# A change to a kernel

A Trainium2 kernel in raw Bass. Each change is traced through the code before it is run; then its result is given, and at the end why.

## The inputs

From the reference program:

~~~python
D_MODEL = 1024
BATCH = 1
SEQ = 256
DEPTH = 1
N_MIXERS = 4
HEAD_DIM = 64
N_Q_HEADS = D_MODEL // HEAD_DIM
N_KV_HEADS = 4
GQA_GROUP = N_Q_HEADS // N_KV_HEADS
ATTN_Q_DIM = N_Q_HEADS * HEAD_DIM
ATTN_KV_DIM = N_KV_HEADS * HEAD_DIM
ATTN_IN_DIM = ATTN_Q_DIM + 2 * ATTN_KV_DIM
SWA_WINDOW = 128
SWA_BLOCK = 128
MOBA_BLOCK = 256
MOBA_TOP_K = 3
MOBA_Q_CHUNK = 64
GLA_HEADS = 4
GLA_KEY_DIM = D_MODEL // (2 * GLA_HEADS)
GLA_VAL_DIM = D_MODEL // GLA_HEADS
GLA_GATE_RANK = 16
GLA_GATE_TEMP = 16.0
GLA_IN_DIM = 2 * GLA_HEADS * GLA_KEY_DIM + 2 * GLA_HEADS * GLA_VAL_DIM + GLA_GATE_RANK
HGRN_EXPAND = 128
HGRN_HEADS = D_MODEL // HGRN_EXPAND
HGRN_KEY_DIM = HGRN_EXPAND
HGRN_VAL_DIM = D_MODEL // HGRN_HEADS
HGRN_IN_DIM = 4 * D_MODEL
LIN_CHUNK = 64
D_FF = ((8 * D_MODEL + 3 * 256 - 1) // (3 * 256)) * 256
RMS_EPS = 1e-6
DEPTH_2 = 2
N_EVEN = (DEPTH_2 + 1) // 2
N_ODD = DEPTH_2 // 2
A_WIDTH = D_MODEL // 2
A_HEADS = 4
A_HEAD_DIM = A_WIDTH // A_HEADS
C_NOPE = 64
def setup_inputs(seed=0):
    out = dict(first_inputs(seed))
    for name, value in second_inputs(seed + 1).items():
        if name != "x":
            out[name + "_2"] = value
    return out
def setup_inputs(seed=0):
    import zlib
    import numpy as np
    out = dict(_drawn_inputs(seed))
    spreads = {}
    factors = {'norm_mix': 3.932,
     'norm_ffn': 3.049,
     'ab_norm_2': 3.131,
     'ab_head_g_2': 8.0,
     'ab_v_g_2': 6.694,
     'ab_bs_2': 6.406,
     'c_norm_2': 8.0,
     'c_q_g_2': 8.0,
     'c_kv_g_2': 8.0,
     'ffn_norm_2': 2.67,
     'final_norm_2': 2.84}
    for name, (base, spread) in spreads.items():
        noise = np.random.default_rng([zlib.crc32(name.encode()), seed]).standard_normal(out[name].shape)
        drawn = base * np.exp(spread * noise) if base else spread * noise
        out[name] = __import__('jax').numpy.asarray(drawn.astype(out[name].dtype))
    for name, factor in factors.items():
        out[name] = (out[name] * factor).astype(out[name].dtype)
    return out
~~~

## The kernel

This version passes the check below. Parts that the changes do not touch are left out, as marked.

~~~python
import math
from contextlib import ExitStack
import concourse.bass as bass
from concourse import mybir
F32 = mybir.dt.float32
F32R = mybir.dt.float32r
I32 = mybir.dt.int32
ALU = mybir.AluOpType
ACT = mybir.ActivationFunctionType
AX = mybir.AxisListType.X
P = 128
SEQ = 256
NT = SEQ // P
DM = 1024
KT = DM // P
# ... lines 16 to 21 left out
CW = 256
N1 = FF1 // CW
N2 = FF2 // CW
AH, AD = 4, 128
AW = AH * AD
BG = 4
# ... lines 28 to 30 left out
QL, KVL = 384, 256
# ... lines 32 to 37 left out
SLOTS = 4
# ... lines 39 to 41 left out
        self.index, self.slot, self.use, self.prev, self.shape = index, slot, use, prev, shape
def weight_schedule():
    uses = {s: [] for s in range(SLOTS)}
    count = [0]
    cycle = list(range(SLOTS))
    at = [0]
    sched = {}
    def add(phase, shape, slot=None):
        if slot is None:
            slot = cycle[at[0] % SLOTS]
            at[0] += 1
        c = count[0]
        count[0] += 1
        prev = uses[slot][-1] if uses[slot] else None
        sched.setdefault(phase, []).append(Chunk(c, slot, len(uses[slot]), prev, shape))
        uses[slot].append(c)
    for _ in range(6):
        add("swa_in", (KT, CW))
    for _ in range(4):
        add("swa_out", (2, DM))
    up, spare, gate, down = [cycle[(at[0] + i) % SLOTS] for i in range(SLOTS)]
    add("ffn1", (KT, CW), up)
    add("ffn1", (KT, CW), spare)
    for _ in range(N1 - 2):
        add("ffn1", (KT, CW), gate)
        add("ffn1", (2, DM), down)
        add("ffn1", (KT, CW), up)
    add("ffn1", (KT, CW), gate)
    add("ffn1", (KT, CW), up)
    add("ffn1", (2, DM), down)
    add("ffn1", (2, DM), spare)
    cycle[:] = gate, up, spare, down
    at[0] = 0
# ... lines 75 to 81 stand in the diff
        add(phase, (KT, CW))
        add(phase, (KT, CW))
        for _ in range(N2 - 2):
            add(phase, (2, DM))
            add(phase, (KT, CW))
# ... lines 87 to 89 left out
    for n in (KVL + CR, KVL + CR, QL, QL):
        add("c_in", (KT // 2, n))
# ... lines 92 to 99 left out
def build(nc, t_in, out):
    sched, n_chunks, plain_slot = weight_schedule()
    order = [c for phase in sched.values() for c in phase]
    ctx = ExitStack()
    with ctx:
        def sb(name, shape, dt=F32):
            return ctx.enter_context(nc.sbuf_tensor(name, shape, dt))
        w_raw = [sb(f"w_raw{s}", [P, SLOT]) for s in range(SLOTS)]
        w_hi = [sb(f"w_hi{s}", [P, SLOT], F32R) for s in range(SLOTS)]
        w_lo = [sb(f"w_lo{s}", [P, SLOT], F32R) for s in range(SLOTS)]
# ... lines 110 to 114 left out
        xT_hi = sb("xT_hi", [P, NT, KT, P], F32R)
# ... lines 116 to 183 left out
        ab_v1 = take(P, NT, AH, AD + 1)
        ab_u = take(P, BG, SEQ)
        ab_vb = take(P, NT, BG * P)
# ... lines 187 to 207 left out
        ab_rc = take(P, NT)
        uT_hi = w_hi[plain_slot][:].rearrange("p (t k c) -> p t k c", t=NT, k=KT)
        uT_lo = w_lo[plain_slot][:].rearrange("p (t k c) -> p t k c", t=NT, k=KT)
# ... lines 211 to 251 left out
        psum = ctx.enter_context(nc.psum_tensor("bank", [P, 8, 512], F32))
        bank = [psum[:, i] for i in range(8)]
        S = {n: ctx.enter_context(nc.semaphore(n)) for n in (
            "hi_done lo_done mm_done acc_done head_loaded head_hi head_lo x0_loaded x1_loaded sinks_loaded small_loaded ws_loaded pos_loaded "
            "gain_loaded cgain_loaded consts_ready dist_step "
            "resid_ready ssq_ready rstd_ready xn_ready t_psum xTh_ready xTl_ready "
            "params_psum params_ready wsT_psum wsT_ready rope_angle rope_ready "
            "act_chain dve_chain pool_chain ab_uh ab_ul ab_r2_ready ab_rc_ready ab_diag_ready ab_R_psum ab_scaled "
# ... lines 260 to 274 left out
        loaded = [ctx.enter_context(nc.semaphore(f"slot{s}_loaded")) for s in range(SLOTS)]
        block = ctx.enter_context(nc.Block())
        ffn_phases = ("ffn2a", "ffn2b")
        AB_OUT_ORDER = (2, 3, 0, 1)
        ab_slot = (4, 5, 6, 7, 0, 1, 2, 3)
        AB_BANK = (4, 5, 6, 7, 0, 1, 2, 3, 4, 6, 7, 6, 7)
# ... lines 281 to 338 left out
        def _(sp):
# ... lines 340 to 352 left out
            def load(ch, src, it=0, stride=0):
                if ch.prev is not None:
                    sp.wait_ge(S["lo_done"], ch.prev + 1 + it * stride)
                sp.dma_start(view(w_raw, ch), src).then_inc(loaded[ch.slot], 16)
            def cols(w, at, n):
                return w.rearrange("(k p) c -> p k c", p=P)[:, :, at:at + n]
# ... lines 359 to 363 left out
            for i, ch in zip((5, 4, 0, 1, 2, 3), sched["swa_in"]):
                if ch.index == 0:
                    for q, done in enumerate((S["head_loaded"], S["head1_loaded"], S["head2_loaded"], loaded[ch.slot])):
                        k = slice(2 * q, 2 * q + 2)
                        sp.dma_start(view(w_raw, ch)[:, k], cols(w, i * CW, CW)[:, k]).then_inc(done, 16)
                    sp.dma_start(x_res[:, 1], t_in["x"][0, P:SEQ]).then_inc(S["x1_loaded"], 16)
                    continue
                if ch.index == SLOTS:
                    small_inputs()
                load(ch, cols(w, i * CW, CW))
            w = by_rows(t_in["swa_w_out"][0])
            for i, ch in enumerate(sched["swa_out"]):
                load(ch, w[:, i])
            gu, dn = by_cols(t_in["ffn_w_gate_up"][0]), by_rows(t_in["ffn_w_down"][0])
            c = sched["ffn1"]
            load(c[0], gu[:, :, 0])
            load(c[1], gu[:, :, N1])
            load(c[2], gu[:, :, 1])
            load(c[3], dn[:, 0])
            load(c[4], gu[:, :, N1 + 1])
            with sp.Fori(0, N1 - 3) as it:
                load(c[5], gu[:, :, it + 2], it, 3)
                load(c[6], dn[:, it + 1], it, 3)
                load(c[7], gu[:, :, it + (N1 + 2)], it, 3)
            load(c[-4], gu[:, :, N1 - 1])
            load(c[-3], gu[:, :, 2 * N1 - 1])
            load(c[-2], dn[:, N1 - 2])
# ... lines 391 to 399 stand in the diff
                load(ch, w[:, i])
            def squared_relu(layer):
                c = sched[ffn_phases[layer]]
                w1, w2 = by_cols(t_in["ffn_w1_2"][layer]), by_rows(t_in["ffn_w2_2"][layer])
                load(c[0], w1[:, :, 0])
                load(c[1], w1[:, :, 1])
                with sp.Fori(0, N2 // 2 - 1) as it:
                    load(c[2], w2[:, 2 * it], it, 4)
                    load(c[3], w1[:, :, 2 * it + 2], it, 4)
                    load(c[4], w2[:, 2 * it + 1], it, 4)
                    load(c[5], w1[:, :, 2 * it + 3], it, 4)
                load(c[-2], w2[:, N2 - 2])
                load(c[-1], w2[:, N2 - 1])
            squared_relu(0)
            w = t_in["c_w_in_2"][0]
            for i, ch in enumerate(sched["c_in"]):
                at, half = ((QL, KVL + CR), (0, QL))[i // 2], slice(4 * (i % 2), 4 * (i % 2) + 4)
                load(ch, cols(w, *at)[:, half])
            for i, ch in enumerate(sched["c_ukv"]):
                load(ch, cols(t_in["c_w_ukv_2"][0], i * DM, DM))
            for i, ch in enumerate(sched["c_uq"]):
                load(ch, cols(t_in["c_w_uq_2"][0], i * 4 * CD, 4 * CD))
            w = by_rows(t_in["c_w_out_2"][0])
            for i, ch in enumerate(sched["c_out"]):
                load(ch, w[:, i])
# ... lines 425 to 434 left out
        def _(pool):
# ... lines 436 to 443 left out
            def norm(*order):
# ... lines 445 to 456 left out
            pool.affine_select(out=sel[:], in_=sel[:], compare_op=ALU.not_equal, fill=1.0, base=0,
                               pattern=[[-1, AH], [0, P]], channel_multiplier=1).then_inc(S["consts_ready"], 1)
# ... lines 459 to 465 left out
            def next_gain(n):
                pool.wait_ge(S["xn_ready"], xn_turn(n, 1, 1))
                pool.wait_ge(S["gain_loaded"], 16 * (n + 1))
                load_gain(n + 2)
# ... lines 470 to 494 left out
            for t in range(NT):
# ... lines 496 to 498 left out
                pool.tensor_tensor(ab_rc[:, t:t + 1], ab_me[:, t:t + 1], minus_half[:, 0:1], ALU.pow).then_inc(S["ab_rc_ready"], 1)
            next_gain(2)
            next_gain(3)
            pool.wait_ge(S["mm_done"], sched["ab_in"][3].index + 1)
            pool.memset(ab_pad[:, :, 0:2], 0.0)
            pool.memset(ab_pad[:, :, 2 + SEQ:PADW], 0.0)
            pool.memset(ab_v1[:, :, :, AD:AD + 1], 1.0).then_inc(S["pads_ready"], 1)
# ... lines 506 to 522 left out
            masks(2)
            masks(3)
            pool.wait_ge(S["vn_ready"], 1)
            for p in range(2):
                group_rstd("h_sumsq", "h_rstd", p + 1, slice(4 * p, 4 * p + 4))
# ... lines 528 to 534 stand in the diff
                step(pool.tensor_scalar(c_ev[:, t:t + 1], c_var[:, t:t + 1], EPS, 0.0, ALU.mult, ALU.add))
                pool.tensor_tensor(c_r[:, t:t + 1], c_var[:, t:t + 1], minus_half[:, 0:1], ALU.pow).then_inc(S["c_var_ready"], 1)
            for i, (t, j) in enumerate(LATENTS):
# ... lines 538 to 543 stand in the diff
                    pool.wait_ge(S["c_R_psum"], n)
                pool.tensor_copy(c_rdx, c_rden[:, :, 4 * n:4 * n + 4].unsqueeze(3).broadcast_to([P, NT, 4, CV])).then_inc(S["c_rdx_ready"], 1)
            norm((7, 0), (7, 1))
        @block.scalar
        def _(act):
# ... lines 549 to 555 left out
            def high(ch, it=0, stride=0):
                act.wait_ge(loaded[ch.slot], 16 * (ch.use + 1) + it * (16 if stride else 0))
                if ch.prev is not None:
                    act.wait_ge(S["mm_done"], ch.prev + 1 + it * stride)
                act.activation(view(w_hi, ch), view(w_raw, ch), ACT.Copy).then_inc(S["hi_done"], 1)
            def high_half(ch, half):
                if half == 0:
                    act.wait_ge(loaded[ch.slot], 16 * (ch.use + 1))
                    act.wait_ge(S["mm_done"], ch.prev + 1)
                ins = act.activation(view(w_hi, ch)[:, half], view(w_raw, ch)[:, half], ACT.Copy)
# ... lines 566 to 587 left out
            def transposed_high(n, t, halves=(0, 1)):
                for half in halves:
                    act.wait_ge(S["t_psum"], 4 * n + 2 * t + half + 1)
                    act.activation(xT_hi[:, t, 4 * half:4 * half + 4, :].rearrange("p k c -> p (k c)"),
                                   bank[2 * t + half][:], ACT.Copy).then_inc(S["xTh_ready"], 1)
# ... lines 593 to 603 left out
            def scaled_high(t, q):
                act.wait_ge(*quarter("head_t", "t_psum", t, q))
                for i in range(2):
                    k = 2 * q + i
                    last = act.activation(xT_hi[:, t, k, :], quarter_bank(q)[:, i * P:(i + 1) * P], ACT.Copy,
                                          scale=gain_cols[:, k:k + 1])
                last.then_inc(quarter("head_xh", "xTh_ready", t, q)[0], 1)
            def head_high(ch, at, ready, done):
                act.wait_ge(ready, 16)
                act.activation(view(w_hi, ch)[:, at], view(w_raw, ch)[:, at], ACT.Copy).then_inc(done, 1)
# ... lines 614 to 628 left out
            act.wait_ge(S["mm_done"], c[0].index + 1)
# ... lines 630 to 643 left out
            def swa_transposed(g, u):
# ... lines 645 to 647 left out
                act.activation(swa_pT[:, g % 2, 4 * u:4 * u + 4, :].rearrange("p a b -> p (a b)"),
                               bank[SWA_PT_BANK[g][u]][:], ACT.Copy).then_inc(S["swa_pt_ready"], 1)
            def swa_operand(g):
                act.wait_ge(S["swa_o_psum"], g + 1)
                act.activation(xT_hi[:, :, 2 * g:2 * g + 2, :], bank[3][:].rearrange("p (k t c) -> p t k c", t=NT, k=2),
                               ACT.Copy).then_inc(S["swa_oh_ready"], 1)
# ... lines 654 to 685 left out
            def silu_gate(ch, i, it=0):
                act.wait_ge(S["mm_done"], ch.index + 1 + 3 * it)
                act.activation(ff_act[:], bank[0][:].rearrange("p (a b) -> p a b", a=2),
                               ACT.Silu).then_inc(S["ff1_sg"], 1)
            def hidden_high(i, it=0, buf=0):
                act.wait_ge(S["ff1_h"], i + 1 + it)
                act.activation(ff_hi[buf][:], ff_h[:], ACT.Copy).then_inc(S["ff1_hi"], 1)
            def first_hidden_high(transposed, count, ready):
                act.wait_ge(S[transposed], count)
                act.activation(ff_hi[0][:], bank[2][:].rearrange("p (a b) -> p a b", a=2), ACT.Copy).then_inc(S[ready], 1)
# ... lines 696 to 719 left out
            c = sched["ab_in"]
            def plain_high(t):
                for half in range(2):
                    act.wait_ge(S["t_psum"], 4 * 2 + 2 * t + half + 1)
                    act.activation(uT_hi[:, t, 4 * half:4 * half + 4, :].rearrange("p k c -> p (k c)"),
                                   bank[2 * t + half][:], ACT.Copy).then_inc(S["ab_uh"], 1)
            def scaled_high(t, half):
# ... lines 727 to 747 stand in the diff
                    last = act.activation(ab_diag[:, t], ident[:], ACT.Copy, scale=ab_rc[:, t:t + 1])
                last.then_inc(S["ab_diag_ready"], 1)
            high_upto(c[1].index + 1)
            plain_high(0)
            sum_squares(2, 0)
            sum_squares(2, 1)
            plain_high(1)
            sum_squares(3, 0)
# ... lines 756 to 771 stand in the diff
            act.activation(g_raw, bank[0][0:16, 0:SEQ], ACT.Identity, bias=gate_b[:]).then_inc(S["g_raw_ready"], 1)
            act.wait_ge(S["pads_ready"], 1)
            act.wait_ge(S["params_ready"], 1)
            high_upto(c[8].index + 1)
            def pairs(i):
                return bank[AB_BANK[i]][:].rearrange("p (a b) -> p a b", a=2)
            for i in range(4):
                ch = c[5 + i]
                act.wait_ge(S["mm_done"], ch.index + 1)
                act.activation(ab_pad[:, 2 * i:2 * i + 2, 2:2 + SEQ], pairs(5 + i), ACT.Copy).then_inc(S["qk_padded"], 1)
                for f in range(2):
                    j = 8 * (CONV // 2) + 2 * i + f
                    last = act.activation(ab_cv[:, 2 * i + f], pairs(5 + i)[:, f], ACT.Copy, scale=pcols[:, j:j + 1])
# ... lines 785 to 789 left out
                high_upto(ch.index + 1 + SLOTS)
            def gating_u(i):
                ch = c[9 + i]
                act.wait_ge(S["mm_done"], ch.index + 1)
                act.activation(ab_u[:, 2 * i:2 * i + 2, :], pairs(9 + i), ACT.Gelu_apprx_tanh).then_inc(S["u_ready"], 1)
            def output_gate(i):
                ch = c[11 + i]
                act.wait_ge(S["mm_done"], ch.index + 1)
                act.activation(ab_sig[:, 2 * i:2 * i + 2, :], pairs(11 + i), ACT.Sigmoid).then_inc(S["sig_ready"], 1)
# ... lines 799 to 805 left out
            def numerators(h):
                for d in range(2):
                    act.wait_ge(S["num_psum"], 2 * h + d + 1)
                    act.activation(ab_num[:, d, h], bank[4 + d][:, 0:2 * (AD + 1)].rearrange("p (t v) -> p t v", t=NT),
                                   ACT.Copy).then_inc(S["num_ready"], 1)
            def full_high(j):
                act.wait_ge(S["ab_full"], j + 1)
                k = ab_slot[j]
                act.activation(xT_hi[:, :, k, :], ab_cv[:, j, :].rearrange("p (t c) -> p t c", t=NT),
                               ACT.Copy).then_inc(S["ab_hi"], 1)
# ... lines 816 to 818 left out
            act.activation(ab_em.rearrange("p d t h -> p t d h"), ab_t[:, :, 2:4, :], ACT.Exp, scale=-1.0).then_inc(S["g_em_ready"], 1)
# ... lines 820 to 824 left out
            decay_weights(2)
            high_upto(c[9].index + 1 + SLOTS)
            numerators(1)
            decay_weights(3)
# ... lines 829 to 837 stand in the diff
            full_high(5)
            high_upto(c[12].index + 1 + SLOTS)
            full_high(6)
            full_high(7)
            o = sched["ab_out"]
            high_upto(o[0].index + 1 + SLOTS)
            high_upto(o[1].index + 1 + SLOTS)
            def relu_square(f, ch, i, buf, it=0):
                act.wait_ge(S["mm_done"], ch.index + 1 + 4 * it)
# ... lines 847 to 851 left out
            def squared_relu(f, after):
                c = sched[ffn_phases[f]]
                act.wait_ge(S["mm_done"], c[0].index + 1)
# ... lines 855 to 887 left out
            def latent_squares(i):
# ... lines 889 to 891 left out
                else:
                    act.wait_ge(S["mm_done"], sched["c_in"][(3, 1)[j]].index + 1)
# ... lines 894 to 896 left out
                act.activation(x_norm[:, t, a], bank[4 + 2 * t + 1 - j][:, 0:a.stop - a.start], ACT.Square,
                               scale=(QL, KVL)[j] ** -0.5, accum_out=c_ss[:, t, j:j + 1]).then_inc(S["c_ssq"], 1)
            def latent_high(i):
                act.wait_ge(S["c_t_psum"], i + 1)
                t, k, src = latent_psum(i)
                act.activation(xT_hi[:, t, k, :], src, ACT.Copy).then_inc(S["c_xh"], 1)
            def high_values(ch):
                act.wait_ge(loaded[ch.slot], 16 * (ch.use + 1))
                act.wait_ge(S["mm_done"], ch.prev + 1)
                act.activation(headed(value_part(w_hi, ch), CV), raw_values(ch), ACT.Copy).then_inc(S["c_vh"], 1)
            def high_keys(ch):
                act.activation(headed(nope_part(w_hi, ch), CN), raw_nope(ch), ACT.Copy).then_inc(S["hi_done"], 1)
                split[0] += 1
            def high_queries(ch):
                act.wait_ge(loaded[ch.slot], 16 * (ch.use + 1))
                act.wait_ge(S["mm_done"], ch.prev + 1)
                act.activation(headed(nope_part(w_hi, ch), CN), raw_nope(ch), ACT.Copy)
                act.activation(headed(rope_part(w_hi, ch), CR), raw_rope(ch), ACT.Copy).then_inc(S["hi_done"], 1)
                split[0] += 1
            def values(count, i, t):
                act.wait_ge(S["c_v_psum"], count)
                act.activation(c_v[:, t, i * 512:(i + 1) * 512], bank[V_BANK[i][t]][:], ACT.Copy).then_inc(S["c_v_ready"], 1)
            def query_tiles(n):
                act.wait_ge(S["c_qn_psum"], n + 1)
                act.activation(c_qn[:, 2 * n:2 * n + 2, :].rearrange("p a b -> p (a b)"), bank[QN_BANK[n]][:],
                               ACT.Copy, scale=-SCALE).then_inc(S["c_qn_ready"], 1)
            def rope_raw(j):
                act.wait_ge(S["mm_done"], sched["c_uq"][2 * j + 1].index + 1)
                act.activation(c_raw[:, j], bank[QR_BANK[j]][:], ACT.Copy).then_inc(S["c_raw_ready"], 1)
# ... lines 926 to 938 left out
            act.activation(c_cs.rearrange("p a b -> p (a b)"), bank[1][:], ACT.Copy, scale=-SCALE).then_inc(S["c_cs_ready"], 1)
# ... lines 940 to 952 left out
            act.activation(c_kr, bank[4][:, 0:SEQ], ACT.Copy).then_inc(S["c_krT_ready"], 1)
# ... lines 954 to 967 left out
            def denominators(n):
# ... lines 969 to 971 left out
                act.activation(c_R, bank[1][:], ACT.Copy).then_inc(S["c_R_ready"], 1)
            def output_high(n):
                act.wait_ge(S["c_of_ready"], n + 1)
                act.activation(xT_hi[:, :, 2 * n:2 * n + 2, :], features(c_of), ACT.Copy).then_inc(S["c_oh"], 1)
# ... lines 976 to 996 left out
        def _(dve):
# ... lines 998 to 1015 left out
            def low_upto(index):
                while split[0] < min(index, n_chunks):
                    low(order[split[0]])
                    split[0] += 1
# ... lines 1020 to 1032 left out
            def add_residual(n, t, js=(0, 1)):
                for j in js:
                    d = HALF_D[j]
                    if (t, j) == (1, 1):
                        dve.wait_ge(S["mm_done"], sched[phase_of_norm[n]][-1].index + 1)
# ... lines 1038 to 1114 left out
            def head_low(ch, at, ready, count, done):
                dve.wait_ge(ready, count)
                dve.tensor_tensor(view(w_lo, ch)[:, at], view(w_raw, ch)[:, at], view(w_hi, ch)[:, at].bitcast(F32),
                                  ALU.subtract).then_inc(done, 1)
            dve.wait_ge(S["gain_cols_psum"], 1)
            dve.tensor_copy(gain_cols[:], bank[6][:, 0:KT]).then_inc(S["gain_cols_ready"], 1)
# ... lines 1121 to 1139 left out
            dve.wait_ge(S["mm_done"], c[1].index + 1)
# ... lines 1141 to 1148 left out
            def queries(i):
                dve.wait_ge(S["mm_done"], c[2 + i].index + 1)
# ... lines 1151 to 1227 left out
            def hidden(ch, i, it=0, buf=0):
                dve.wait_ge(S["ff1_sg"], i + 1 + it)
                dve.wait_ge(S["mm_done"], ch.index + 1 + 3 * it)
# ... lines 1231 to 1240 left out
            dve.wait_ge(S["mm_done"], c[1].index + 1)
# ... lines 1242 to 1272 left out
            def plain_low(t, halves=(0, 1)):
                for half in halves:
                    dve.wait_ge(S["ab_uh"], 2 * t + half + 1)
                    k = slice(4 * half, 4 * half + 4)
                    dve.tensor_tensor(uT_lo[:, t, k, :].rearrange("p k c -> p (k c)"), bank[2 * t + half][:],
                                      uT_hi[:, t, k, :].rearrange("p k c -> p (k c)").bitcast(F32),
                                      ALU.subtract).then_inc(S["ab_ul"], 1)
# ... lines 1280 to 1350 left out
            dve.wait_ge(S["vb_ready"], 2)
# ... lines 1352 to 1363 left out
            def full_low(j):
                dve.wait_ge(S["ab_hi"], j + 1)
                k = ab_slot[j]
                dve.tensor_tensor(xT_lo[:, :, k, :], ab_cv[:, j, :].rearrange("p (t c) -> p t c", t=NT),
                                  xT_hi[:, :, k, :].bitcast(F32), ALU.subtract).then_inc(S["ab_lo"], 1)
# ... lines 1369 to 1389 left out
            def sumsq_of_outputs(p):
                hs = slice(2 * p, 2 * p + 2)
                dve.wait_ge(S["num_ready"], 4 * (p + 1))
# ... lines 1393 to 1403 left out
                for d in range(2):
                    n = ab_num[:, d, hs, :, 0:AD]
                    last = dve.tensor_tensor(n, n, ab_rd[:, d, hs].unsqueeze(3).broadcast_to([P, 2, NT, AD]), ALU.mult)
                step(last)
                hsum = ab_num[:, 0, hs, :, 0:AD]
                step(dve.tensor_tensor(hsum, hsum, ab_num[:, 1, hs, :, 0:AD], ALU.add))
# ... lines 1410 to 1412 left out
            def normalised_outputs(p):
                hs = slice(2 * p, 2 * p + 2)
                dve.wait_ge(S["h_rstd"], p + 1)
                rs = ab_rs[:, 4 * p:4 * p + 4].rearrange("p (h t) -> p h t", t=NT).unsqueeze(3).broadcast_to([P, 2, NT, AD])
                dve.tensor_tensor(sq[:, hs], ab_num[:, 0, hs, :, 0:AD], rs, ALU.mult).then_inc(S["hn_ready"], 1)
            def gated_outputs(p):
                dve.wait_ge(S["sig_ready"], p + 1)
# ... lines 1420 to 1426 left out
            weighted_scores(3)
            low_upto(c[10].index + 1 + SLOTS)
            normalised_outputs(0)
            for j in range(4):
# ... lines 1431 to 1440 stand in the diff
            full_low(7)
            o = sched["ab_out"]
            low_upto(o[0].index + 1 + SLOTS)
            low_upto(o[1].index + 1 + SLOTS)
# ... lines 1445 to 1452 left out
            def squared_relu(f, after):
# ... lines 1454 to 1457 left out
                low_upto(c[4].index + 1)
                hidden2(f, 1, 1)
                low_upto(c[5].index + 1)
# ... lines 1461 to 1538 left out
            def key_tiles(i, m):
                if m == 0:
                    dve.wait_ge(S["c_k_psum"], i + 1)
                else:
                    dve.wait_ge(S["mm_done"], sched["c_ukv"][i].index + 1)
# ... lines 1544 to 1640 left out
        def _(pe):
            def product(out, sh, sl, mh, ml, first, last):
                pe.matmul(out, sh, mh, start=first, stop=False)
                pe.matmul(out, sh, ml, start=False, stop=False)
                return pe.matmul(out, sl, mh, start=False, stop=last)
            def arrived(ch, it=0, stride=0):
                pe.wait_ge(S["lo_done"], ch.index + 1 + it * stride)
            def feature_major(ch, dst, between=None):
                hi, lo = view(w_hi, ch), view(w_lo, ch)
                n = ch.shape[1]
                for f in range(max(1, n // P)):
# ... lines 1652 to 1655 left out
                    for k in range(KT):
                        if ch.index == 1 and f == 0 and k == KT // 2:
                            arrived(ch)
                        last = product(o, hi[:, k, f * w:(f + 1) * w], lo[:, k, f * w:(f + 1) * w],
                                       xT_hi[:, :, k, :], xT_lo[:, :, k, :], k == 0, k == KT - 1)
                last.then_inc(S["mm_done"], 1)
            def token_major(ch, dst, kts=KT, k0=0, ts=(0, 1), tile0=None, low_count=None, at=()):
                hi, lo = view(w_hi, ch), view(w_lo, ch)
                for t in ts:
                    for k in range(kts):
                        if low_count and k % 4 == 0:
                            pe.wait_ge(S["xTl_ready"], low_count + k // 4)
                        for kk, action in at:
                            if k == kk:
                                action()
                        last = product(dst[t], xT_hi[:, t, k0 + k, :], xT_lo[:, t, k0 + k, :], hi[:, k, :], lo[:, k, :],
                                       k == 0, k == kts - 1)
                    if t == 0 and tile0:
# ... lines 1674 to 1680 stand in the diff
                        if norm and (t, j) == ((1, 0) if norm in UNSCALED else (1, 1)):
                            transpose_tile(0, norm)
                        for k in range(2):
                            last = product(bank[4 + 2 * t + j][:], stat_hi(t, k), stat_lo(t, k),
                                           hi[:, k, 512 * j:512 * j + 512], lo[:, k, 512 * j:512 * j + 512],
# ... lines 1686 to 1692 stand in the diff
                accumulate(ch, lambda t, k: xT_hi[:, t, 2 * i + k, :], lambda t, k: xT_lo[:, t, 2 * i + k, :], **more)
            def transpose_tile(t, n=None, halves=(0, 1)):
                for half in halves:
                    if n is not None:
                        pe.wait_ge(S["xn_ready"], xn_turn(n, t, half))
                    for k in range(4):
                        kk = 4 * half + k
                        last = pe.transpose(bank[2 * t + half][:, k * P:(k + 1) * P],
                                            x_norm[:, t, kk * P:(kk + 1) * P], ident[:])
                    last.then_inc(S["t_psum"], 1)
            def enter(use, n, visits, before_last=None):
                if n in (0, 3):
                    transpose_tile(0, n)
                if n in DEFERRED:
                    visits[0](0, low_count=4 * use + 1, at=((5, lambda: transpose_tile(1, n, (0,))), (7, lambda: transpose_tile(1, n, (1,)))))
                else:
                    visits[0](0, low_count=4 * use + 1)
# ... lines 1710 to 1712 left out
                for visit in visits:
                    if before_last and visit is visits[-1]:
                        before_last()
                    if visit is visits[0]:
                        visit(1, low_count=4 * use + 3)
# ... lines 1718 to 1722 left out
            def hidden_transposes(ready, count, done):
                def blocks():
# ... lines 1725 to 1729 left out
                    last.then_inc(S[done], 1)
# ... lines 1731 to 1744 left out
            pe.transpose(bank[6][:, 0:KT], gain_rows[:], ident[0:KT, 0:KT]).then_inc(S["gain_cols_psum"], 1)
# ... lines 1746 to 1755 left out
            def head_values(t, q):
# ... lines 1757 to 1762 left out
                hi, lo = view(w_hi, c[0]), view(w_lo, c[0])
# ... lines 1764 to 1774 left out
            last.then_inc(S["mm_done"], 1)
# ... lines 1776 to 1902 left out
            first, second = by_tile(c[0], halves(0)), by_tile(c[1], halves(1))
            first(0, low_count=4 + 1)
            second(0, at=((4, lambda: transpose_tile(1, 1, (0,))), (6, lambda: transpose_tile(1, 1, (1,)))))
            first(1, low_count=4 + 3)
            second(1)
            gate(c[2], 1, between=hidden_transposes("ff1_h", 1, "ff1_t"))
            down(c[3], 0, first=True)
# ... lines 1910 to 1920 left out
            down(c[-2], N1 - 2, ts=(0,))
            down(c[-1], N1 - 1, buf=1, ts=(0,), end=True, phase_end=True)
            down(c[-2], N1 - 2, ts=(1,))
            down(c[-1], N1 - 1, buf=1, ts=(1,), end=True, phase_end=True, norm=3)
            c = sched["ab_in"]
            def projection(i):
                arrived(c[i])
                feature_major(c[i], bank[AB_BANK[i]])
# ... lines 1929 to 1949 stand in the diff
            pe.wait_ge(S["v1_ready"], 1)
            for t in range(NT):
                last = pe.matmul(bank[4][:, t * P:(t + 1) * P], ab_ones, ab_diag[:, t, :], start=True, stop=True)
            last.then_inc(S["ab_R_psum"], 1)
            plain_visit(2, 1)
            plain_visit(3, 0)
            plain_visit(3, 1)
            pe.wait_ge(S["xTl_ready"], 4 * 2 + 4)
            for i in range(4, 9):
                projection(i)
                if i == 8:
                    pe.wait_ge(S["g_rows_ready"], 1)
                    pe.wait_ge(S["conv_begun"], 1)
                    for t in range(NT):
                        for k in range(4):
                            at = 16 * t + 4 * k
                            last = pe.transpose(bank[1][:, at:at + 4], g_am[:, k, t * P:(t + 1) * P], ident[0:AH, 0:AH])
                    last.then_inc(S["g_cols_psum"], 1)
            def decay_rows(h):
                if h == 0:
                    pe.wait_ge(S["g_raw_ready"], 1)
                if h == 1:
                    pe.wait_ge(S["g_cols_ready"], 1)
                if h >= 2:
                    pe.wait_ge(S["e_exp"], 4 * (h - 1))
                pe.matmul(bank[h % 2][:], sel[:, h, :], g_nM.rearrange("p d t -> p (d t)"),
                          start=True, stop=True).then_inc(S["nM_psum"], 1)
            def scores_T(h):
                if h == 0:
                    pe.wait_ge(S["qk_ready"], 1)
                    pe.wait_ge(S["v1_ready"], 2)
# ... lines 1981 to 1986 left out
            def summed(h):
                pe.wait_ge(S["w_ready"], h + 1)
                for d in range(2):
                    if h == 0:
                        pe.wait_ge(S["v1_ready"], 2)
                    else:
                        pe.wait_ge(S["num_ready"], 2 * (h - 1) + d + 1)
# ... lines 1994 to 1996 left out
                    for t, srcs in blocks:
                        for m, (s, at) in enumerate(srcs):
                            last = pe.matmul(b[:, t * (AD + 1):(t + 1) * (AD + 1)], w[:, at:at + P], ab_v1[:, s, h, :],
                                             start=m == 0, stop=m == len(srcs) - 1)
                    last.then_inc(S["num_psum"], 1)
            def spatial_mixing():
                pe.wait_ge(S["vn_ready"], 1)
                pe.wait_ge(S["u_ready"], 2)
                for g in range(BG):
                    for n in range(NT):
                        at = (g % 2) * SEQ + n * P
                        last = pe.matmul(bank[6 + g // 2][:, at:at + P], ab_vb[:, n, g * P:(g + 1) * P], wsT[:, g, :],
# ... lines 2009 to 2011 left out
            pe.wait_ge(S["vb_ready"], 2)
            projection(9)
            decay_rows(0)
            decay_rows(1)
# ... lines 2016 to 2023 stand in the diff
            decay_rows(3)
            pe.wait_ge(S["sp_read"], BG)
            projection(11)
            scores_T(3)
# ... lines 2028 to 2032 left out
                        at = (h % 2) * SEQ + t * P
                        last = pe.transpose(bank[2 + p][:, at:at + P], ab_sq[:, 2 * h + t, :], ident[:])
                last.then_inc(S["hT_psum"], 1)
            projection(12)
# ... lines 2037 to 2046 stand in the diff
            for t in range(NT):
                if t == 0:
                    pe.wait_ge(S["ab_lo"], 6)
                operand_out(o[2], AB_OUT_ORDER[2], ts=(t,))
                if t == 0:
                    pe.wait_ge(S["ab_lo"], 8)
                operand_out(o[3], AB_OUT_ORDER[3], ts=(t,), end=True, phase_end=True, norm=4)
# ... lines 2054 to 2056 left out
            def down2(f, ch, i, buf, it=0, **more):
                arrived(ch, it, 4)
                pe.wait_ge(S["ff2_lo"], N2 * f + i + 1 + 2 * it)
                accumulate(ch, lambda t, k: ff_hi[buf][:, k, t * P:(t + 1) * P],
                           lambda t, k: ff_lo[buf][:, k, t * P:(t + 1) * P], **more)
            def squared_relu(f, use, n):
# ... lines 2063 to 2065 left out
                down2(f, c[2], 0, 0, first=True)
# ... lines 2067 to 2079 left out
            def entry(part):
                def visit(t, low_count=None, at=()):
                    for i in range(2):
# ... lines 2083 to 2085 left out
                        if low_count:
                            pe.wait_ge(S["xTl_ready"], low_count + i)
                        hi, lo = view(w_hi, ch), view(w_lo, ch)
# ... lines 2089 to 2095 left out
                        if t == NT - 1:
                            last.then_inc(S["mm_done"], 1)
# ... lines 2098 to 2113 left out
            def values(i, t):
# ... lines 2115 to 2117 left out
                hi, lo = value_part(w_hi, ch), value_part(w_lo, ch)
# ... lines 2119 to 2128 left out
            def keys(i):
                ch = sched["c_ukv"][i]
                arrived(ch)
                hi, lo = nope_part(w_hi, ch), nope_part(w_lo, ch)
                for m in range(2):
                    for j in range(2):
                        last = feature_tile(bank[K_BANK[i][m]][:, j * SEQ:(j + 1) * SEQ], hi, lo, LAT_TILES[1], 2 * m + j)
                    last.then_inc(S["c_k_psum" if m == 0 else "mm_done"], 1)
            def queries(n):
                ch = sched["c_uq"][n]
                arrived(ch)
                hi, lo = nope_part(w_hi, ch), nope_part(w_lo, ch)
# ... lines 2141 to 2145 left out
                last.then_inc(S["mm_done"], 1)
# ... lines 2147 to 2282 left out
~~~

## The check

Each version is built for the chip and then run in the instruction-level simulator with its race detector on. The run must end, and the outputs must be finite and agree with the reference within bounds. A version can fail by a data race, a semaphore race, a deadlock, NaN or inf, wrong values, a read of memory that it has not written, or a refusal by the build. The simulator fills memory that was never written with NaN and refuses most reads of bytes that still belong to an earlier tile.

## Change 1, to the kernel above

~~~diff
--- before.py
+++ after.py
@@ -75,7 +75,7 @@
     for i in range(13):
         if i == 3:
             at[0] += 1
-        add("ab_in", (KT, 16 if i == 4 else CW))
+        add("ab_in", (KT // 2, 2 * CW) if i < 4 else (KT, 16 if i == 4 else CW))
     for _ in range(4):
         add("ab_out", (2, DM))
     def squared_relu(phase):
@@ -391,9 +391,10 @@
             load(c[-1], dn[:, N1 - 1])
             w = t_in["ab_w_in_2"][0]
             uv = 4 * AW + 16
-            at = ([i * CW for i in (4, 5)] + [uv + i * CW for i in (2, 3)] + [4 * AW] + [i * CW for i in range(4)]
-                  + [uv + i * CW for i in (0, 1)] + [3 * AW, 3 * AW + CW])
-            for a, ch in zip(at, sched["ab_in"]):
+            for i, ch in enumerate(sched["ab_in"][:4]):
+                load(ch, cols(w, (4 * CW, uv + 2 * CW)[i // 2], 2 * CW)[:, KT // 2 * (i % 2):KT // 2 * (i % 2) + KT // 2])
+            at = [4 * AW] + [i * CW for i in range(4)] + [uv + i * CW for i in (0, 1)] + [3 * AW, 3 * AW + CW]
+            for a, ch in zip(at, sched["ab_in"][4:]):
                 load(ch, cols(w, a, ch.shape[1]))
             w = by_rows(t_in["ab_w_out_2"][0])
             for i, ch in zip(AB_OUT_ORDER, sched["ab_out"]):
@@ -528,7 +529,6 @@
             next_gain(4)
             pool.dma_start(c_gain[:, 0:QL], t_in["c_q_g_2"].broadcast_to([P, QL])).then_inc(S["cgain_loaded"], 16)
             pool.dma_start(c_gain[:, QL:QL + KVL], t_in["c_kv_g_2"].broadcast_to([P, KVL])).then_inc(S["cgain_loaded"], 16)
-            next_gain(5)
             for t in range(NT):
                 pool.wait_ge(S["ssq_ready"], half_turn(5, t, 1))
                 step(pool.tensor_scalar(c_var[:, t:t + 1], ssq[:, t, 0:1], ssq[:, t, 1:2], EPS, ALU.add, ALU.add))
@@ -538,6 +538,7 @@
                 pool.wait_ge(S["c_ssq"], i + 1)
                 step(pool.tensor_scalar(c_ms[:, t, j:j + 1], c_ss[:, t, j:j + 1], c_ev[:, t:t + 1], 0.0, ALU.add, ALU.add))
                 pool.tensor_tensor(c_rs[:, t, j:j + 1], c_ms[:, t, j:j + 1], minus_half[:, 0:1], ALU.pow).then_inc(S["c_rstd"], 1)
+            next_gain(5)
             for n in range(QUADS):
                 pool.wait_ge(S["c_rden_ready"], n + 1)
                 if n:
@@ -727,21 +728,16 @@
                 act.wait_ge(S["ab_scaled"], 2 * t + half + 1)
                 act.activation(xT_hi[:, t, 4 * half:4 * half + 4, :].rearrange("p k c -> p (k c)"),
                                bank[2 * t + half][:], ACT.Copy).then_inc(S["xTh_ready"], 1)
-            def mixing_values(i):
-                ch = c[i]
-                act.wait_ge(S["mm_done"], ch.index + 1)
+            def mixing_values():
+                act.wait_ge(S["mm_done"], c[1].index + 1)
                 for t in range(NT):
-                    last = act.activation(ab_v1[:, t, 2 * i:2 * i + 2, 0:AD],
-                                          bank[AB_BANK[i]][:, t * 256:t * 256 + 256].rearrange("p (a b) -> p a b", a=2),
-                                          ACT.Copy, scale=ab_rc[:, t:t + 1])
-                last.then_inc(S["v1_ready"], 1)
-            def spatial_values(i):
-                ch = c[2 + i]
-                act.wait_ge(S["mm_done"], ch.index + 1)
+                    act.activation(ab_v1[:, t, :, 0:AD], bank[4 + t][:].rearrange("p (a b) -> p a b", a=AH),
+                                   ACT.Copy, scale=ab_rc[:, t:t + 1]).then_inc(S["v1_ready"], 1)
+            def spatial_values():
+                act.wait_ge(S["mm_done"], c[3].index + 1)
                 for t in range(NT):
-                    last = act.activation(ab_vb[:, t, i * CW:(i + 1) * CW], bank[AB_BANK[2 + i]][:, t * CW:(t + 1) * CW],
-                                          ACT.Gelu_apprx_tanh, scale=ab_rc[:, t:t + 1])
-                last.then_inc(S["vb_ready"], 1)
+                    act.activation(ab_vb[:, t, :], bank[6 + t][:], ACT.Gelu_apprx_tanh,
+                                   scale=ab_rc[:, t:t + 1]).then_inc(S["vb_ready"], 1)
             def token_factors():
                 act.wait_ge(S["ab_rc_ready"], NT)
                 for t in range(NT):
@@ -756,16 +752,14 @@
             sum_squares(3, 1)
             high_upto(c[2].index + 1)
             token_factors()
-            mixing_values(0)
             high_upto(c[3].index + 1)
-            mixing_values(1)
+            mixing_values()
             high_upto(c[4].index + 1)
             for t in range(NT):
                 for half in range(2):
                     scaled_high(t, half)
             high_upto(c[5].index + 1)
-            spatial_values(0)
-            spatial_values(1)
+            spatial_values()
             high_upto(c[6].index + 1)
             act.wait_ge(S["small_loaded"], 64)
             act.wait_ge(S["mm_done"], c[4].index + 1)
@@ -829,9 +823,9 @@
             high_upto(c[10].index + 1 + SLOTS)
             numerators(2)
             output_gate(0)
-            output_gate(1)
             for j in range(4):
                 full_high(j)
+            output_gate(1)
             numerators(3)
             high_upto(c[11].index + 1 + SLOTS)
             full_high(4)
@@ -1431,10 +1425,10 @@
                 full_low(j)
             gated_outputs(0)
             sumsq_of_outputs(1)
-            low_upto(c[11].index + 1 + SLOTS)
-            normalised_outputs(1)
             full_low(4)
             full_low(5)
+            normalised_outputs(1)
+            low_upto(c[11].index + 1 + SLOTS)
             gated_outputs(1)
             low_upto(c[12].index + 1 + SLOTS)
             full_low(6)
@@ -1674,7 +1668,8 @@
                         last.then_inc(S[tile0], 1)
                     if t == NT - 1:
                         last.then_inc(S["mm_done"], 1)
-            def accumulate(ch, stat_hi, stat_lo, first=False, end=False, ts=(0, 1), js=(0, 1), phase_end=False, norm=None):
+            def accumulate(ch, stat_hi, stat_lo, first=False, end=False, ts=(0, 1), js=(0, 1), phase_end=False, norm=None,
+                           done=(1, 1)):
                 hi, lo = view(w_hi, ch), view(w_lo, ch)
                 for t in ts:
                     for j in js:
@@ -1686,7 +1681,7 @@
                                            first and k == 0, end and k == 1)
                         if phase_end and (t, j) != (1, 1):
                             last.then_inc(S["acc_done"], 1)
-                    if (t, j) == (1, 1):
+                    if (t, j) == done:
                         last.then_inc(S["mm_done"], 1)
             def operand_out(ch, i, **more):
                 arrived(ch)
@@ -1929,21 +1924,23 @@
             def plain_visit(i, t, low_count=None, at=()):
                 if t == 0:
                     arrived(c[i])
+                if low_count:
+                    pe.wait_ge(S["ab_ul"], low_count)
                 hi, lo = view(w_hi, c[i]), view(w_lo, c[i])
-                for k in range(KT):
-                    if low_count and k % 4 == 0:
-                        pe.wait_ge(S["ab_ul"], low_count + k // 4)
+                half = i % 2
+                for k in range(KT // 2):
                     for kk, action in at:
                         if k == kk:
                             action()
-                    last = product(bank[AB_BANK[i]][:, t * CW:(t + 1) * CW], uT_hi[:, t, k, :], uT_lo[:, t, k, :],
-                                   hi[:, k, :], lo[:, k, :], k == 0, k == KT - 1)
+                    kt = KT // 2 * half + k
+                    last = product(bank[4 + 2 * (i // 2) + t][:], uT_hi[:, t, kt, :], uT_lo[:, t, kt, :], hi[:, k, :], lo[:, k, :],
+                                   half == 0 and k == 0, half == 1 and k == KT // 2 - 1)
                 if t == NT - 1:
                     last.then_inc(S["mm_done"], 1)
-            plain_visit(0, 0, low_count=1, at=((5, lambda: transpose_tile(1, 3, (0,))), (7, lambda: transpose_tile(1, 3, (1,)))))
-            plain_visit(0, 1, low_count=3)
+            plain_visit(0, 0, low_count=1, at=((2, lambda: transpose_tile(1, 3, (0,))),))
+            plain_visit(0, 1, low_count=3, at=((1, lambda: transpose_tile(1, 3, (1,))),))
             plain_visit(1, 0)
-            plain_visit(1, 1)
+            plain_visit(1, 1, low_count=4)
             plain_visit(2, 0)
             pe.wait_ge(S["ab_diag_ready"], 1)
             pe.wait_ge(S["consts_ready"], 4)
@@ -2016,8 +2013,8 @@
             projection(10)
             scores_T(0)
             scores_T(1)
+            decay_rows(2)
             summed(0)
-            decay_rows(2)
             spatial_mixing()
             scores_T(2)
             summed(1)
@@ -2037,10 +2034,12 @@
             outputs_T(0)
             summed(3)
             o = sched["ab_out"]
+            pe.wait_ge(S["ab_lo"], 2)
+            pe.wait_ge(S["sig_ready"], 2)
+            operand_out(o[0], AB_OUT_ORDER[0], first=True, ts=(1,), done=None)
+            pe.wait_ge(S["num_ready"], 8)
+            operand_out(o[0], AB_OUT_ORDER[0], first=True, ts=(0,), done=(0, 1))
             pe.wait_ge(S["ab_lo"], 4)
-            pe.wait_ge(S["num_ready"], 8)
-            pe.wait_ge(S["sig_ready"], 2)
-            operand_out(o[0], AB_OUT_ORDER[0], first=True)
             operand_out(o[1], AB_OUT_ORDER[1], ts=(0,))
             outputs_T(1)
             operand_out(o[1], AB_OUT_ORDER[1], ts=(1,))
~~~

### Trace

1. Hunks in order.
 - Schedule: `ab_in` chunks 0 to 3 become (4, 512) instead of (8, 256).
 - SP: those four load column ranges 1024 and uv+512, each split by k halves.
 - Pool: `next_gain(5)` moves behind the `LATENTS` loop.
 - ACT: `mixing_values` and `spatial_values` work per token tile from banks 4+t and 6+t, one increment each on `v1_ready` and `vb_ready`. `output_gate(1)` moves behind `full_high(0..3)`.
 - DVE: `full_low(4)`, `full_low(5)` move before `normalised_outputs(1)` and `low_upto(c[11]...)`.
 - PE: `accumulate` gains `done`; `plain_visit` is rebuilt on k halves; `decay_rows(2)` moves before `summed(0)`; `operand_out(o[0])` is split into t=1, then t=0.

2. Shapes and columns. 4·512 = 2048 elements per partition, the same as 8·256, so the slot fits. The old columns for chunks 0, 1 were 4·256 to 6·256, that is 1024 to 1535; now `4 * CW` with width 512 gives the same. The old chunks 2, 3 were uv+512 to uv+1023; now the same. The slice `KT // 2 * (i % 2)` gives k tiles 0..3 for even i and 4..7 for odd i, and `kt = KT // 2 * half + k` matches.

3. Does each visit wait for the half of uT that it reads? `plain_low` increments `ab_ul` at 2t+half+1. Visit (0,0) reads t0 half 0 and waits 1. Visit (0,1) reads t1 half 0 and waits 3. Visit (1,0) reads t0 half 1, count 2, already covered by 3. Visit (1,1) waits 4. The transposes of tile 1 are issued at k=2 of visit (0,0) and k=1 of visit (0,1), before the waits for 3 and 4 that depend on them. No cycle.

4. Accumulation groups. Bank 4 gets start at (0,0) k=0 and stop at (1,0) k=3; bank 5 at (0,1) and (1,1); banks 6 and 7 likewise for i=2, 3. Each open group has its own bank, 512 fp32 wide, so no `first_mm` clears another group's bits (the Trainium skill's PSUM page says the clear covers one bank). The transposes go to banks 2 and 3.

5. Is bank 4 free for the `ab_R` matmul? `pe.wait_ge(S["v1_ready"], 1)` now means t=0 was read, which is all of bank 4. ACT may still read bank 5, a different bank. `ab_v1` readers wait for 2, and the printed `vb_ready` waits ask for 2, so both tiles are in.

6. ACT order around it: `high_upto(c[3])` now precedes mixing. By the cycle (gate, up, spare, skip, gate), c[3].prev is c[0], whose `mm_done` comes from visit (0,1); nothing there needs mixing. c[6] overwrites the slot that appears to hold uT; `spatial_values` waits `c[3].index + 1` before `high_upto(c[6])`. That order is kept.

7. Pool. `next_gain(5)` waits for `xn_ready` of norm 5 and loads gain 7, used only by the last norm. The latent work does not use gain 7. Moving it costs only time.

8. `decay_rows(2)` writes bank 0 after `e_exp` reaches 4. The printed wait is unchanged, and the earlier place does not depend on `summed(0)`. Lines of the exponent work are left out; nothing printed makes another reader of bank 0.

9. `o[0]` split. `AB_OUT_ORDER[0]` is 2, so k slots 4, 5 are read, filled by j=0, 1, and `ab_lo` 2 covers them. t=1 writes banks 6, 7; `sig_ready` 2 shows projections 11 and 12 were read out. t=0 writes banks 4, 5 after `num_ready` 8. `done=None` gives no increment and `(0, 1)` gives one, so `mm_done` rises once for o[0]. o[1] uses slots 6, 7 after `ab_lo` 4. This part holds.

10. The ACT move. Question: what did `output_gate(1)` stand in front of? It holds `act.wait_ge(S["mm_done"], ch.index + 1)` with `ch = c[12]`. The next calls, `full_high(0..3)`, do `act.activation(xT_hi[:, :, k, :], ab_cv[:, j, :]...)` with k = 4, 5, 6, 7, on both token tiles. `projection(12)` is `feature_major(c[12], ...)`, whose matmuls take `xT_hi[:, :, k, :], xT_lo[:, :, k, :]` for all k in 0..7. So the old order made projection 12 finish reading xT_hi before slot 4 was overwritten.

11. What waits remain in front of `full_high(0)`? On ACT: `high_upto(c[10].index + 1 + SLOTS)` waits at most for c[10]; `numerators(2)` waits `num_psum` 6, from `summed(2)`; `output_gate(0)` waits `c[11].index + 1`; then `ab_full` 1.
 On PE, projection 11 comes before `scores_T(3)`, and projection 12 later. The exact place of `summed(2)` is in left-out lines, but it cannot be the closing event unless it stands behind projection 12, and the printed lines after that are `outputs_T(0)` and `summed(3)`. So `num_psum` 6 precedes projection 12.

12. Could `ab_full` carry the order? Its producer is left out. The first four j fill the spatial half (slots 4..7). `sp_read` is waited on by PE before projection 11, so the spatial banks are read before projection 12 starts. On DVE, `gated_outputs` waits for `sig_ready`, but serves j=4 onward and stands after `full_low(0..3)`. Nothing printed ties j 0..3 to `mm_done` of c[12], and the passing order did not need such a tie.

13. Consequence. ACT can write `xT_hi[:, :, 4]` to `[:, :, 7]` while PE streams the two feature tiles of projection 12, or before it starts. `full_low(0..3)` on DVE follows `ab_hi` and likewise writes `xT_lo` slots 4..7 with no wait on c[12]. Engines are ordered only by semaphores, so these are unordered write-after-read pairs in SBUF. If ACT wins, the output gate would also be computed from wrong operands.

14. Remaining places. DVE: `full_low(4)` needs `full_high(4)`, which needs `ab_full` 5 from `gated_outputs(0)`, printed earlier on DVE; ACT reaches it after `numerators(3)`, fed by `summed(3)`, which waits only `num_ready` 6 and `w_ready` 4. No cycle: `output_gate(1)` waits for projection 12, which does not wait for ACT there. By `full_high(4)` the c[12] wait has been passed, so slots 0..3 are safe.

15. Weighing. The k-half rebuild and the split o[0] hold on the printed lines. The removed order between projection 12's reads of xT and `full_high`/`full_low` for j 0..3 is a fault on any schedule the race detector sees, met before wrong values are compared. The one doubt is the unseen producer of `ab_full`. The forecast is a data race on xT_hi.

Verdict before the run: it fails with a data race (chance of passing: 7 in 100).

### Result

The version failed with a data race.

~~~text
RaceCondition: Single-core race (core 0)
WRITE(xT_hi) without proper synchronization with prior op READ(xT_hi) which is PE instruction #2403, but this WRITE is only synchronized with PE instructions through #2388.
Prior Instruction I-4170 :  PE Matmult out=[dt.float32@bank_set+3584:[[4096, 128], [1, 256]]] in=[dt.float32r@xT_hi_set+512:[[2048, 128], [1024, 2], [1, 128]], dt.float32r@w_lo2_set+1024:[[2048, 128], [1, 128]]] start_tensor_calc=False stop_tensor_calc=False tile_size=(128, 128) tile_position=(0, 0) 
Current Instruction I-940 : ACT Activation wait:S[ab_full]>=1 out=[dt.float32r@xT_hi_set+512:[[2048, 128], [1024, 2], [1, 128]]] in=[dt.float32@arena_set+2080:[[13700, 128], [1, 256]], 0, 1, 0] func=ActivationFunctionType.Copy  update:S[ab_hi]++1
~~~

## Trying a fix

Steps 10 and 13 found this. The READ is projection 12: output +3584 is bank 7, `w_lo2` +1024 is k=4. I-940 is `full_high(0)`, writing `xT_hi` +512, slot 4; its PE order ends at #2388, before #2403. Projection 12 must finish first.

~~~diff
--- before.py
+++ after.py
@@ -824,4 +824,5 @@
             numerators(2)
             output_gate(0)
+            act.wait_ge(S["mm_done"], c[12].index + 1)
             for j in range(4):
                 full_high(j)
~~~

The wait orders `full_high(0..3)` after projection 12, and `full_low(0..3)` inherits it through `ab_hi`, so both halves of xT are safe. `output_gate(1)` stays in its new place. No count changes. A cycle is unlikely: the passing order held the same wait here inside `output_gate(1)`. What weighs against is the part not yet reached: the split o[0] and the moved `next_gain(5)`, which rest partly on left-out lines. Chance of passing: 86 in 100.

The patched version passed the check.

The run confirms the added wait: the race is gone, and no other fault showed in the simulator; the patched version was not run on a chip. It cures the fault and keeps every moved line. With the wait, `full_high(0..3)`, and `full_low(0..3)` through `ab_hi`, can no longer overlap projection 12, an overlap that the change allowed only by racing. The wait inside `output_gate(1)` is now met already. The split `o[0]` and the moved `next_gain(5)` passed with the rest; no run tested either alone.

## Why change 1 failed

The Trainium skill's architecture page says that engines run in parallel and are ordered only by semaphores, so a buffer that another engine reads may be overwritten only once waits, direct or through other engines, cover the last of those reads. Before the change, the `c[12]` wait inside `output_gate(1)` gave that order by its place alone. A chip would be exposed too: an early ACT write can spoil the gate's operands.

The trace in hindsight. The forecast before the first run was right, by the real cause. Steps 10 to 13 decided it, and the message settles the doubt about `ab_full`: it does not carry the order to `projection(12)`. The patched version bears this out.

Step 14 is unsupported in "waits only `num_ready` 6 and `w_ready` 4": for h = 3, d = 1, `2 * (h - 1) + d + 1` gives 6, but the lines between are left out, so "only" is not shown; also PE must first pass `outputs_T(0)`.

Step 8's "nothing printed makes another reader of bank 0" is false as written: the printed `g_raw` activation reads `bank[0]`, though `decay_rows(0)` waits for it through `g_raw_ready`. The readers of `decay_rows(2)`'s result and step 6's "appears to hold uT" rested on left-out lines. Step 11 holds: `summed(3)` needs `num_ready` 6, so `summed(2)` comes before it, and of the printed calls only `outputs_T(0)` stands between `projection(12)` and `summed(3)`.

To carry over. When a step that holds a wait is moved behind writes that the wait also guarded, check which remaining wait, direct or through another engine, orders the last read by another engine before the first overwrite.
